# Batched matrix product of transposed a with b, fp32 in and out

A Trainium2 kernel in Tile, and a series of changes to it. Each change is traced through the code, then its result is given.

The kernel computes `a[i].T @ b[i]` for 16 batches of 512 by 512 matrices, with bf16 operands and fp32 accumulation. SP loads fp32 tiles into five rotating slots for each input, the vector engine casts them into two bf16 slots, and TensorE runs a hardware loop that handles two batches a trip, each in its own four PSUM banks. The scalar engine copies each batch out of PSUM in two halves into one of eight `o_ts` slots, and SP stores that slot to `out`. All of this stands in one `tile_critical` section, so hand-made semaphores give the order: `s_a` and `s_b` for landed loads, `s_acast` for slots to refill, `s_bcast` and `s_ev0` as tokens that TensorE takes, `s_mm` for finished matmuls, `s_ev1` for finished outputs and `s_o` for landed stores.

## The reference

~~~python
import numpy as np
def setup_inputs():
    batch, m, k, n = 16, 512, 512, 512
    return {
        "a": np.random.randn(batch, k, m).astype(np.float32),
        "b": np.random.randn(batch, k, n).astype(np.float32),
    }
def reference(a: np.ndarray, b: np.ndarray) -> np.ndarray:
    return np.matmul(a.transpose(0, 2, 1), b).astype(np.float32)
import numpy as _np_drawn
_drawn = setup_inputs
def setup_inputs():
    _np_drawn.random.seed(125490926)
    return _drawn()
~~~

## The kernel

This version passes the check below.

~~~python
from contextlib import ExitStack
import concourse.bass as bass
import concourse.tile as tile
from concourse import bass_utils, mybir
from concourse._compat import with_exitstack
@with_exitstack
def kernel_body(
    ctx: ExitStack,
    tc: tile.TileContext,
    a: bass.AP,
    b: bass.AP,
    out: bass.AP,
):
    nc = tc.nc
    P = 128
    batch, K, M = a.shape
    _, _, N = b.shape
    KO = K // P
    MO = M // P
    f32 = mybir.dt.float32
    bf = mybir.dt.bfloat16
    a_v = a.rearrange("bat (ki ko) m -> bat ki ko m", ko=KO)
    b_v = b.rearrange("bat (ki ko) n -> bat ki ko n", ko=KO)
    out_v = out.rearrange("bat (mi mo) n -> bat mi mo n", mo=MO)
    LAG = 6
    NL = 5
    NB = 2
    NO = LAG + 2
    H = MO // 2
    pool = ctx.enter_context(tc.tile_pool(name="sb", bufs=1))
    psum = ctx.enter_context(tc.tile_pool(name="ps", bufs=1, space=bass.MemoryType.PSUM))
    a_ts = [pool.tile([P, KO, M], f32, name=f"a{j}") for j in range(NL)]
    b_ts = [pool.tile([P, KO, N], f32, name=f"b{j}") for j in range(NL)]
    abf_ts = [pool.tile([P, KO, M], bf, name=f"abf{j}") for j in range(NB)]
    bbf_ts = [pool.tile([P, KO, N], bf, name=f"bbf{j}") for j in range(NB)]
    o_ts = [pool.tile([P, MO, N], f32, name=f"o{j}") for j in range(NO)]
    ps_ts = [psum.tile([P, 2, N], f32, name=f"ps{j}") for j in range(NB * H)]
    s_a = [tc.alloc_semaphore(f"s_a{j}") for j in range(NL)]
    s_b = [tc.alloc_semaphore(f"s_b{j}") for j in range(NL)]
    s_o = [tc.alloc_semaphore(f"s_o{j}") for j in range(NO)]
    s_acast = tc.alloc_semaphore("s_acast")
    s_bcast = tc.alloc_semaphore("s_bcast")
    s_mm = tc.alloc_semaphore("s_mm")
    s_ev0 = tc.alloc_semaphore("s_ev0")
    s_ev1 = tc.alloc_semaphore("s_ev1")
    with tc.tile_critical(no_gpsimd_drain=True):
        def load(i):
            j = i % NL
            if i >= NL:
                nc.sync.wait_ge(s_acast, i - NL + 2)
            nc.sync.dma_start(a_ts[j][:], a_v[i]).then_inc(s_a[j], 16)
            nc.sync.dma_start(b_ts[j][:], b_v[i]).then_inc(s_b[j], 16)
        def store(i):
            nc.sync.wait_ge(s_ev1, i + 1)
            nc.sync.dma_start(out_v[i], o_ts[i % NO][:]).then_inc(s_o[i % NO], 16)
        for i in range(LAG):
            load(i)
        for i in range(batch):
            if i + LAG < batch:
                load(i + LAG)
            store(i)
        for j in range(NO):
            nc.sync.wait_ge(s_o[j], 16 * len(range(j, batch, NO)))
        for i in range(batch):
            n = 16 * (i // NL + 1)
            if i >= NB:
                nc.vector.wait_ge(s_mm, H * (i - NB + 1))
            nc.vector.wait_ge(s_a[i % NL], n)
            nc.vector.tensor_copy(out=abf_ts[i % NB][:], in_=a_ts[i % NL][:]).then_inc(s_acast, 1)
            nc.vector.wait_ge(s_b[i % NL], n)
            nc.vector.tensor_copy(out=bbf_ts[i % NB][:], in_=b_ts[i % NL][:]).then_inc(s_bcast, 1)
        nc.tensor.sem_inc(s_ev0, 1)
        with nc.tensor.Fori(0, batch // NB):
            for u in range(NB):
                a_m = abf_ts[u][:].rearrange("p ko (mi mo) -> p ko mo mi", mo=MO)
                nc.tensor.wait_ge(s_bcast, 1).then_inc(s_bcast, -1)
                nc.tensor.wait_ge(s_ev0, 1).then_inc(s_ev0, -1)
                for mo in range(MO):
                    for ko in range(KO):
                        mm = nc.tensor.matmul(
                            ps_ts[u * H + mo // 2][:, mo % 2, :],
                            a_m[:, ko, mo, :],
                            bbf_ts[u][:, ko, :],
                            start=(ko == 0),
                            stop=(ko == KO - 1),
                        )
                    if mo % 2:
                        mm.then_inc(s_mm, 1)
        for i in range(batch):
            if i >= NO:
                nc.scalar.wait_ge(s_o[i % NO], 16 * (i // NO))
            for h in range(H):
                nc.scalar.wait_ge(s_mm, H * i + h + 1)
                nc.scalar.copy(
                    out=o_ts[i % NO][:, 2 * h:2 * h + 2, :], in_=ps_ts[(i % NB) * H + h][:]
                ).then_inc(s_ev1 if h else s_ev0, 1)
_INS = ['a', 'b']
_OUTS = [((16, 512, 512), 'float32')]
def kernel(**inputs):
    import numpy as _np
    import concourse.bacc as _bacc
    import concourse.tile as _tile
    from concourse import mybir as _mybir
    from concourse.bass_utils import run_bass_kernel_spmd as _run
    nc = _bacc.Bacc("TRN2", target_bir_lowering=False, num_devices=1)
    arrays, args = {}, []
    for name in _INS:
        a = _np.ascontiguousarray(inputs[name])
        if a.dtype.kind in "iu":
            a = a.astype(_np.int64)
        arrays[f"in_{name}_dram"] = a
        args.append(nc.dram_tensor(f"in_{name}_dram", a.shape, _mybir.dt.from_np(a.dtype), kind="ExternalInput").ap())
    for i, (shape, dtype) in enumerate(_OUTS):
        dt = _mybir.dt.from_np(_np.dtype(dtype))
        args.append(nc.dram_tensor(f"out_{i}_dram", shape, dt, kind="ExternalOutput").ap())
    with _tile.TileContext(nc) as tc:
        kernel_body(tc, *args)
    r = _run(nc, [arrays], core_ids=[0])
    got = tuple(r.results[0][f"out_{i}_dram"] for i in range(len(_OUTS)))
    return got[0]
~~~

## The check

Each version is built for the chip and then run in the instruction-level simulator with its race detector on. The run must end, and the outputs must be finite and agree with the reference within bounds. A version can fail by a data race (a PSUM bank conflict among them), a semaphore race, a deadlock, NaN or inf, wrong values, a read of memory that it has not written, or a refusal by the build. The simulator fills memory that was never written with NaN and refuses most reads of bytes that still belong to an earlier tile. Tile gives a tile its slot at its first write; tiles of one tag take their slots in the order in which the code first writes them, while other ready work may be reordered; a deadlock over slots is found when the kernel is built.

## Change 1, to the kernel above

~~~diff
--- before.py
+++ after.py
@@ -22,10 +22,8 @@
     a_v = a.rearrange("bat (ki ko) m -> bat ki ko m", ko=KO)
     b_v = b.rearrange("bat (ki ko) n -> bat ki ko n", ko=KO)
     out_v = out.rearrange("bat (mi mo) n -> bat mi mo n", mo=MO)
-    LAG = 6
-    NL = 5
+    NL = 3
     NB = 2
-    NO = LAG + 2
     H = MO // 2
     pool = ctx.enter_context(tc.tile_pool(name="sb", bufs=1))
     psum = ctx.enter_context(tc.tile_pool(name="ps", bufs=1, space=bass.MemoryType.PSUM))
@@ -33,11 +31,13 @@
     b_ts = [pool.tile([P, KO, N], f32, name=f"b{j}") for j in range(NL)]
     abf_ts = [pool.tile([P, KO, M], bf, name=f"abf{j}") for j in range(NB)]
     bbf_ts = [pool.tile([P, KO, N], bf, name=f"bbf{j}") for j in range(NB)]
-    o_ts = [pool.tile([P, MO, N], f32, name=f"o{j}") for j in range(NO)]
+    o_ts = [pool.tile([P, MO, N], f32, name=f"o{j}") for j in range(batch)]
     ps_ts = [psum.tile([P, 2, N], f32, name=f"ps{j}") for j in range(NB * H)]
     s_a = [tc.alloc_semaphore(f"s_a{j}") for j in range(NL)]
     s_b = [tc.alloc_semaphore(f"s_b{j}") for j in range(NL)]
-    s_o = [tc.alloc_semaphore(f"s_o{j}") for j in range(NO)]
+    s_o = tc.alloc_semaphore("s_o")
+    s_w = tc.alloc_semaphore("s_w")
+    s_z = tc.alloc_semaphore("s_z")
     s_acast = tc.alloc_semaphore("s_acast")
     s_bcast = tc.alloc_semaphore("s_bcast")
     s_mm = tc.alloc_semaphore("s_mm")
@@ -51,16 +51,15 @@
             nc.sync.dma_start(a_ts[j][:], a_v[i]).then_inc(s_a[j], 16)
             nc.sync.dma_start(b_ts[j][:], b_v[i]).then_inc(s_b[j], 16)
         def store(i):
+            if i == 0:
+                nc.sync.wait_ge(s_w, 16)
             nc.sync.wait_ge(s_ev1, i + 1)
-            nc.sync.dma_start(out_v[i], o_ts[i % NO][:]).then_inc(s_o[i % NO], 16)
-        for i in range(LAG):
+            nc.sync.dma_start(out_v[i], o_ts[i][:]).then_inc(s_o, 16)
+        for i in range(batch):
             load(i)
         for i in range(batch):
-            if i + LAG < batch:
-                load(i + LAG)
             store(i)
-        for j in range(NO):
-            nc.sync.wait_ge(s_o[j], 16 * len(range(j, batch, NO)))
+        nc.sync.wait_ge(s_o, 16 * batch)
         for i in range(batch):
             n = 16 * (i // NL + 1)
             if i >= NB:
@@ -86,13 +85,15 @@
                         )
                     if mo % 2:
                         mm.then_inc(s_mm, 1)
+        nc.gpsimd.memset(o_ts[0][:, 0, 0:P], 0.0).then_inc(s_z, 1)
+        nc.scalar.wait_ge(s_z, 1)
+        nc.scalar.dma_start(out_v[0][:, 0, 0:P], o_ts[0][:, 0, 0:P]).then_inc(s_w, 16)
+        nc.scalar.wait_ge(s_w, 16)
         for i in range(batch):
-            if i >= NO:
-                nc.scalar.wait_ge(s_o[i % NO], 16 * (i // NO))
             for h in range(H):
                 nc.scalar.wait_ge(s_mm, H * i + h + 1)
                 nc.scalar.copy(
-                    out=o_ts[i % NO][:, 2 * h:2 * h + 2, :], in_=ps_ts[(i % NB) * H + h][:]
+                    out=o_ts[i][:, 2 * h:2 * h + 2, :], in_=ps_ts[(i % NB) * H + h][:]
                 ).then_inc(s_ev1 if h else s_ev0, 1)
 _INS = ['a', 'b']
 _OUTS = [((16, 512, 512), 'float32')]
~~~

The change gives every batch its own output tile, cuts the load buffers to three, issues all loads ahead of the stores, and adds a zero-filled write to part of `out_v[0]` from the scalar queue. Two things are to be checked: whether the tiles of `pool` together fit a partition of SBUF, and whether `s_z` and `s_w` order that write against the later accesses to `o_ts[0]` and `out_v[0]`.

Each `a_ts` and `b_ts` tile holds 4 × 512 fp32, 8 KiB a partition, so `NL = 3` gives 24 KiB a list. `abf_ts` and `bbf_ts` take two tiles of 4 KiB, 8 KiB a list. `o_ts` has 16 tiles of 8 KiB, 128 KiB. The sum is 192 KiB, below the roughly 208 KiB that the Trainium skill's page "SBUF — State Buffer" gives as usable.

The memset of `o_ts[0][:, 0, 0:P]` raises `s_z`, and the scalar queue waits for it before its `dma_start`. That DMA adds 16 to `s_w`. The scalar engine waits for those 16 before its first copy into `o_ts[0]`, and SP waits for them in `store(0)`, so the zeros have landed before either overwrites tile or output.

The scalar copies now wait on `s_mm` alone in their loop, so stores behind all loads block nothing. `load(i)` awaits `s_acast` at `i - 1`, supplied by batches 0 to `i - 2`, whose loads are already issued.

Verdict: it passes the check.

Result: the version passed the check.

## Change 2, to the kernel above

~~~diff
--- before.py
+++ after.py
@@ -15,85 +15,98 @@
     P = 128
     batch, K, M = a.shape
     _, _, N = b.shape
-    KO = K // P
-    MO = M // P
     f32 = mybir.dt.float32
     bf = mybir.dt.bfloat16
-    a_v = a.rearrange("bat (ki ko) m -> bat ki ko m", ko=KO)
-    b_v = b.rearrange("bat (ki ko) n -> bat ki ko n", ko=KO)
-    out_v = out.rearrange("bat (mi mo) n -> bat mi mo n", mo=MO)
-    LAG = 6
-    NL = 5
+    G = 2
+    Q = P // G
+    R = K // Q
+    pairs = batch // G
+    a_v = a.rearrange("(pair g) (q r) m -> pair (g q) r m", g=G, r=R)
+    b_v = b.rearrange("(pair g) (q r) n -> pair (g q) r n", g=G, r=R)
+    out_v = out.rearrange("(pair g) (c t) n -> pair c g t n", g=G, t=M // P)
+    LAG = 3
+    NL = 3
     NB = 2
-    NO = LAG + 2
-    H = MO // 2
+    NO = LAG + 1
+    T = M // P
+    H = T // 2
     pool = ctx.enter_context(tc.tile_pool(name="sb", bufs=1))
     psum = ctx.enter_context(tc.tile_pool(name="ps", bufs=1, space=bass.MemoryType.PSUM))
-    a_ts = [pool.tile([P, KO, M], f32, name=f"a{j}") for j in range(NL)]
-    b_ts = [pool.tile([P, KO, N], f32, name=f"b{j}") for j in range(NL)]
-    abf_ts = [pool.tile([P, KO, M], bf, name=f"abf{j}") for j in range(NB)]
-    bbf_ts = [pool.tile([P, KO, N], bf, name=f"bbf{j}") for j in range(NB)]
-    o_ts = [pool.tile([P, MO, N], f32, name=f"o{j}") for j in range(NO)]
-    ps_ts = [psum.tile([P, 2, N], f32, name=f"ps{j}") for j in range(NB * H)]
+    a_ts = [pool.tile([P, R, M], f32, name=f"a{j}") for j in range(NL)]
+    b_ts = [pool.tile([P, R, N], f32, name=f"b{j}") for j in range(NL)]
+    abf_ts = [pool.tile([P, R, M], bf, name=f"abf{j}") for j in range(NB)]
+    bbf_ts = [pool.tile([P, R, N], bf, name=f"bbf{j}") for j in range(NB)]
+    o_ts = [pool.tile([P, G, T, N], f32, name=f"o{j}") for j in range(NO)]
+    dve_done = pool.tile([1, pairs], f32, name="dve_done")
+    act_done = pool.tile([1, pairs], f32, name="act_done")
+    ps_ts = [[psum.tile([P, 2, N], f32, name=f"ps{g}{h}") for h in range(H)] for g in range(G)]
     s_a = [tc.alloc_semaphore(f"s_a{j}") for j in range(NL)]
     s_b = [tc.alloc_semaphore(f"s_b{j}") for j in range(NL)]
     s_o = [tc.alloc_semaphore(f"s_o{j}") for j in range(NO)]
     s_acast = tc.alloc_semaphore("s_acast")
     s_bcast = tc.alloc_semaphore("s_bcast")
     s_mm = tc.alloc_semaphore("s_mm")
-    s_ev0 = tc.alloc_semaphore("s_ev0")
-    s_ev1 = tc.alloc_semaphore("s_ev1")
+    s_ev = [tc.alloc_semaphore(f"s_ev{h}") for h in range(H)]
+    s_out = tc.alloc_semaphore("s_out")
     with tc.tile_critical(no_gpsimd_drain=True):
         def load(i):
             j = i % NL
             if i >= NL:
-                nc.sync.wait_ge(s_acast, i - NL + 2)
+                nc.sync.wait_ge(s_acast, 2 * (i - NL) + 2)
             nc.sync.dma_start(a_ts[j][:], a_v[i]).then_inc(s_a[j], 16)
             nc.sync.dma_start(b_ts[j][:], b_v[i]).then_inc(s_b[j], 16)
         def store(i):
-            nc.sync.wait_ge(s_ev1, i + 1)
+            nc.sync.wait_ge(s_out, i + 1)
             nc.sync.dma_start(out_v[i], o_ts[i % NO][:]).then_inc(s_o[i % NO], 16)
         for i in range(LAG):
             load(i)
-        for i in range(batch):
-            if i + LAG < batch:
+        for i in range(pairs):
+            if i + LAG < pairs:
                 load(i + LAG)
             store(i)
         for j in range(NO):
-            nc.sync.wait_ge(s_o[j], 16 * len(range(j, batch, NO)))
-        for i in range(batch):
+            nc.sync.wait_ge(s_o[j], 16 * len(range(j, pairs, NO)))
+        for i in range(pairs):
             n = 16 * (i // NL + 1)
             if i >= NB:
-                nc.vector.wait_ge(s_mm, H * (i - NB + 1))
+                nc.vector.wait_ge(s_mm, G * H * (i - NB + 1))
             nc.vector.wait_ge(s_a[i % NL], n)
             nc.vector.tensor_copy(out=abf_ts[i % NB][:], in_=a_ts[i % NL][:]).then_inc(s_acast, 1)
             nc.vector.wait_ge(s_b[i % NL], n)
             nc.vector.tensor_copy(out=bbf_ts[i % NB][:], in_=b_ts[i % NL][:]).then_inc(s_bcast, 1)
-        nc.tensor.sem_inc(s_ev0, 1)
-        with nc.tensor.Fori(0, batch // NB):
+            nc.vector.memset(dve_done[:, i:i + 1], 0.0).then_inc(s_acast, 1)
+        for h in range(H):
+            nc.tensor.sem_inc(s_ev[h], 1)
+        with nc.tensor.Fori(0, pairs // NB):
             for u in range(NB):
-                a_m = abf_ts[u][:].rearrange("p ko (mi mo) -> p ko mo mi", mo=MO)
+                a_m = abf_ts[u][:].rearrange("p r (c t) -> p r t c", t=T)
                 nc.tensor.wait_ge(s_bcast, 1).then_inc(s_bcast, -1)
-                nc.tensor.wait_ge(s_ev0, 1).then_inc(s_ev0, -1)
-                for mo in range(MO):
-                    for ko in range(KO):
-                        mm = nc.tensor.matmul(
-                            ps_ts[u * H + mo // 2][:, mo % 2, :],
-                            a_m[:, ko, mo, :],
-                            bbf_ts[u][:, ko, :],
-                            start=(ko == 0),
-                            stop=(ko == KO - 1),
-                        )
-                    if mo % 2:
-                        mm.then_inc(s_mm, 1)
-        for i in range(batch):
+                for h in range(H):
+                    nc.tensor.wait_ge(s_ev[h], 1).then_inc(s_ev[h], -1)
+                    for t in (2 * h, 2 * h + 1):
+                        for r in range(R):
+                            for g in range(G):
+                                rows = slice(g * Q, (g + 1) * Q)
+                                mm = nc.tensor.matmul(
+                                    ps_ts[g][h][:, t % 2, :],
+                                    a_m[rows, r, t],
+                                    bbf_ts[u][rows, r, :],
+                                    start=(r == 0),
+                                    stop=(r == R - 1),
+                                )
+                                if t % 2 and r == R - 1:
+                                    mm.then_inc(s_mm, 1)
+        for i in range(pairs):
             if i >= NO:
                 nc.scalar.wait_ge(s_o[i % NO], 16 * (i // NO))
             for h in range(H):
-                nc.scalar.wait_ge(s_mm, H * i + h + 1)
-                nc.scalar.copy(
-                    out=o_ts[i % NO][:, 2 * h:2 * h + 2, :], in_=ps_ts[(i % NB) * H + h][:]
-                ).then_inc(s_ev1 if h else s_ev0, 1)
+                for g in range(G):
+                    nc.scalar.wait_ge(s_mm, G * H * i + G * h + g + 1)
+                    ev = nc.scalar.copy(
+                        out=o_ts[i % NO][:, g, 2 * h:2 * h + 2, :], in_=ps_ts[g][h][:]
+                    )
+                ev.then_inc(s_ev[h], 1)
+            nc.scalar.copy(out=act_done[:, i:i + 1], in_=o_ts[i % NO][0:1, 0, 0, 0:1]).then_inc(s_out, 1)
 _INS = ['a', 'b']
 _OUTS = [((16, 512, 512), 'float32')]
 def kernel(**inputs):
~~~

The change processes batches in pairs, each on 64 partitions, and signals `s_out` from a scalar copy of one `o_ts` element into `act_done`. Two things are to be checked: whether the `s_acast` count awaited in `load` means both casts from the slot have finished, and whether that final copy's read of `o_ts[i % NO]` is ordered after the scalar write of the same element.

For each pair the vector queue casts `a` (one to `s_acast`), casts `b` (one to `s_bcast`) and clears an element of `dve_done` (one to `s_acast`). `load(i)` awaits `2 * (i - NL) + 2`, the count that the memset of pair `i - NL` completes. The queue is strict FIFO, so both casts from the slot are over.

In pair 0 the scalar copy for `h = 0`, `g = 0` writes element `[0, 0, 0, 0]` of `o_ts[0]`, and the copy into `act_done` reads it back. Between them stand waits for `s_mm` at 2, 3 and 4. Pair 0's matmuls raise those, using the tokens from `nc.tensor.sem_inc(s_ev[h], 1)`, so no such count follows a scalar write.

The Trainium skill's page "VectorE: DVE Perf Modes" reports that AWS's compiler treats a same-engine read after write as needing a semaphore. None orders this read, which is a data race. `act_done` is just a write target, so a stale element never reaches `out`, but the check still refuses the read.

Verdict: it fails with a data race.

Result: the version failed with a data race.

~~~text
RaceCondition: Single-core race (core 0)
READ(o0_71) without proper synchronization with prior op WRITE(o0_71) which is Activation instruction #1, but this READ is only synchronized with Activation instructions through #0.
Prior Instruction I-314 : ACT TensorCopy wait:S[s_mm]>=1 out=[dt.float32@o0_71_set:[[4096, 128], [1, 1024]]] in=[dt.float32@ps00_77_set:[[1024, 128], [1, 1024]]] 
Current Instruction I-321 : ACT TensorCopy out=[dt.float32@act_done_76_set:[[8, 1], [1, 1]]] in=[dt.float32@o0_71_set:[[4096, 1], [1, 1]]]  update:S[s_out]++1
~~~

## Change 3, to the kernel above

~~~diff
--- before.py
+++ after.py
@@ -47,7 +47,7 @@
         def load(i):
             j = i % NL
             if i >= NL:
-                nc.sync.wait_ge(s_acast, i - NL + 2)
+                nc.sync.wait_ge(s_acast, 2 * (i - NL) + 2)
             nc.sync.dma_start(a_ts[j][:], a_v[i]).then_inc(s_a[j], 16)
             nc.sync.dma_start(b_ts[j][:], b_v[i]).then_inc(s_b[j], 16)
         def store(i):
~~~

The change makes `load` wait for `s_acast` to reach `2 * (i - NL) + 2` instead of `i - NL + 2`. Two things are to be checked: whether the awaited count means that the casts reading `a_ts[j]` and `b_ts[j]` have finished, and whether every awaited count can be reached by casts whose loads are issued before that wait.

`s_acast` rises by one a batch, with the cast of `a`. Slot `i % 5` was last read by the two casts of batch `i - 5`, and both are over once the `a` cast of batch `i - 4` has finished, at count `i - 3`. The new count is `2i - 8`: it is 2 for `load(5)`, equal to `i - 3`, and larger for every later load. The slots stay protected.

SP awaits 2, 4, 6 and 8 for loads 5 to 8. For `load(8)`, loads 0 to 7 are issued and can feed eight casts. `load(9)`, reached in the trip `i = 3`, awaits `2 * 4 + 2`, ten casts. Loads 0 to 8 are issued by then, enough for nine.

The tenth cast is batch 9's, and it waits for `s_a[4]` at `16 * (9 // 5 + 1)`, 32. Slot 4 has had only `load(4)`, worth 16. The other 16 come from the `dma_start` in `load(9)`, behind SP's wait. SP waits for the tenth cast, the tenth cast waits for SP, and neither moves.

Verdict: it deadlocks.

Result: the version deadlocked.

~~~text
DeadlockException: Deadlock detected!
simulate(): machine quiescent with 9 timeline(s) still parked — deadlock:
  Core 0: DVE waits for SP, SP waits for DVE.
  The program has branches, so an instruction said to be still to come may never run.
  Core 0: DVE is stuck at I-217 (TensorCopy, kernel.py:69): s_a4 (Sem104) is 16 and must be >= 32. SP I-118 (DMACopy, kernel.py:51) would add 16, but SP is stuck at it; 1 more instruction would add to it.
  Core 0: SP is stuck at I-118 (DMACopy, kernel.py:51): s_acast (Sem118) is 9 and must be >= 10. DVE I-217 (TensorCopy, kernel.py:69) would add 1, but DVE is stuck at it; 6 more instructions would add to it.
[cut]
~~~

## Change 4, to the kernel above

~~~diff
--- before.py
+++ after.py
@@ -15,85 +15,98 @@
     P = 128
     batch, K, M = a.shape
     _, _, N = b.shape
-    KO = K // P
-    MO = M // P
     f32 = mybir.dt.float32
     bf = mybir.dt.bfloat16
-    a_v = a.rearrange("bat (ki ko) m -> bat ki ko m", ko=KO)
-    b_v = b.rearrange("bat (ki ko) n -> bat ki ko n", ko=KO)
-    out_v = out.rearrange("bat (mi mo) n -> bat mi mo n", mo=MO)
-    LAG = 6
-    NL = 5
+    G = 2
+    Q = P // G
+    R = K // Q
+    pairs = batch // G
+    a_v = a.rearrange("(pair g) (q r) m -> pair (g q) r m", g=G, r=R)
+    b_v = b.rearrange("(pair g) (q r) n -> pair (g q) r n", g=G, r=R)
+    out_v = out.rearrange("(pair g) (c t) n -> pair c g t n", g=G, t=M // P)
+    LAG = 3
+    NL = 3
     NB = 2
-    NO = LAG + 2
-    H = MO // 2
+    NO = LAG + 1
+    T = M // P
+    H = T // 2
     pool = ctx.enter_context(tc.tile_pool(name="sb", bufs=1))
     psum = ctx.enter_context(tc.tile_pool(name="ps", bufs=1, space=bass.MemoryType.PSUM))
-    a_ts = [pool.tile([P, KO, M], f32, name=f"a{j}") for j in range(NL)]
-    b_ts = [pool.tile([P, KO, N], f32, name=f"b{j}") for j in range(NL)]
-    abf_ts = [pool.tile([P, KO, M], bf, name=f"abf{j}") for j in range(NB)]
-    bbf_ts = [pool.tile([P, KO, N], bf, name=f"bbf{j}") for j in range(NB)]
-    o_ts = [pool.tile([P, MO, N], f32, name=f"o{j}") for j in range(NO)]
-    ps_ts = [psum.tile([P, 2, N], f32, name=f"ps{j}") for j in range(NB * H)]
+    a_ts = [pool.tile([P, R, M], f32, name=f"a{j}") for j in range(NL)]
+    b_ts = [pool.tile([P, R, N], f32, name=f"b{j}") for j in range(NL)]
+    abf_ts = [pool.tile([P, R, M], bf, name=f"abf{j}") for j in range(NB)]
+    bbf_ts = [pool.tile([P, R, N], bf, name=f"bbf{j}") for j in range(NB)]
+    o_ts = [pool.tile([P, G, T, N], f32, name=f"o{j}") for j in range(NO)]
+    dve_done = pool.tile([1, pairs], f32, name="dve_done")
+    act_done = pool.tile([1, pairs], f32, name="act_done")
+    ps_ts = [[psum.tile([P, 2, N], f32, name=f"ps{g}{h}") for h in range(H)] for g in range(G)]
     s_a = [tc.alloc_semaphore(f"s_a{j}") for j in range(NL)]
     s_b = [tc.alloc_semaphore(f"s_b{j}") for j in range(NL)]
     s_o = [tc.alloc_semaphore(f"s_o{j}") for j in range(NO)]
     s_acast = tc.alloc_semaphore("s_acast")
     s_bcast = tc.alloc_semaphore("s_bcast")
     s_mm = tc.alloc_semaphore("s_mm")
-    s_ev0 = tc.alloc_semaphore("s_ev0")
-    s_ev1 = tc.alloc_semaphore("s_ev1")
+    s_ev = [tc.alloc_semaphore(f"s_ev{h}") for h in range(H)]
+    s_out = tc.alloc_semaphore("s_out")
     with tc.tile_critical(no_gpsimd_drain=True):
         def load(i):
             j = i % NL
             if i >= NL:
-                nc.sync.wait_ge(s_acast, i - NL + 2)
+                nc.sync.wait_ge(s_acast, 2 * (i - NL) + 2)
             nc.sync.dma_start(a_ts[j][:], a_v[i]).then_inc(s_a[j], 16)
             nc.sync.dma_start(b_ts[j][:], b_v[i]).then_inc(s_b[j], 16)
         def store(i):
-            nc.sync.wait_ge(s_ev1, i + 1)
+            nc.sync.wait_ge(s_out, i + 1)
             nc.sync.dma_start(out_v[i], o_ts[i % NO][:]).then_inc(s_o[i % NO], 16)
         for i in range(LAG):
             load(i)
-        for i in range(batch):
-            if i + LAG < batch:
+        for i in range(pairs):
+            if i + LAG < pairs:
                 load(i + LAG)
             store(i)
         for j in range(NO):
-            nc.sync.wait_ge(s_o[j], 16 * len(range(j, batch, NO)))
-        for i in range(batch):
+            nc.sync.wait_ge(s_o[j], 16 * len(range(j, pairs, NO)))
+        for i in range(pairs):
             n = 16 * (i // NL + 1)
             if i >= NB:
-                nc.vector.wait_ge(s_mm, H * (i - NB + 1))
+                nc.vector.wait_ge(s_mm, G * H * (i - NB + 1))
             nc.vector.wait_ge(s_a[i % NL], n)
             nc.vector.tensor_copy(out=abf_ts[i % NB][:], in_=a_ts[i % NL][:]).then_inc(s_acast, 1)
             nc.vector.wait_ge(s_b[i % NL], n)
             nc.vector.tensor_copy(out=bbf_ts[i % NB][:], in_=b_ts[i % NL][:]).then_inc(s_bcast, 1)
-        nc.tensor.sem_inc(s_ev0, 1)
-        with nc.tensor.Fori(0, batch // NB):
+            nc.vector.memset(dve_done[:, i:i + 1], 0.0).then_inc(s_acast, 1)
+        for h in range(H):
+            nc.tensor.sem_inc(s_ev[h], 1)
+        with nc.tensor.Fori(0, pairs // NB):
             for u in range(NB):
-                a_m = abf_ts[u][:].rearrange("p ko (mi mo) -> p ko mo mi", mo=MO)
+                a_m = abf_ts[u][:].rearrange("p r (c t) -> p r t c", t=T)
                 nc.tensor.wait_ge(s_bcast, 1).then_inc(s_bcast, -1)
-                nc.tensor.wait_ge(s_ev0, 1).then_inc(s_ev0, -1)
-                for mo in range(MO):
-                    for ko in range(KO):
-                        mm = nc.tensor.matmul(
-                            ps_ts[u * H + mo // 2][:, mo % 2, :],
-                            a_m[:, ko, mo, :],
-                            bbf_ts[u][:, ko, :],
-                            start=(ko == 0),
-                            stop=(ko == KO - 1),
-                        )
-                    if mo % 2:
-                        mm.then_inc(s_mm, 1)
-        for i in range(batch):
+                for h in range(H):
+                    nc.tensor.wait_ge(s_ev[h], 1).then_inc(s_ev[h], -1)
+                    for t in (2 * h, 2 * h + 1):
+                        for r in range(R):
+                            for g in range(G):
+                                rows = slice(g * Q, (g + 1) * Q)
+                                mm = nc.tensor.matmul(
+                                    ps_ts[g][h][:, t % 2, :],
+                                    a_m[rows, r, t],
+                                    bbf_ts[u][rows, r, :],
+                                    start=(r == 0),
+                                    stop=(r == R - 1),
+                                )
+                                if t % 2 and r == R - 1:
+                                    mm.then_inc(s_mm, 1)
+        for i in range(pairs):
             if i >= NO:
                 nc.scalar.wait_ge(s_o[i % NO], 16 * (i // NO))
             for h in range(H):
-                nc.scalar.wait_ge(s_mm, H * i + h + 1)
-                nc.scalar.copy(
-                    out=o_ts[i % NO][:, 2 * h:2 * h + 2, :], in_=ps_ts[(i % NB) * H + h][:]
-                ).then_inc(s_ev1 if h else s_ev0, 1)
+                for g in range(G):
+                    nc.scalar.wait_ge(s_mm, G * H * i + G * h + g + 1)
+                    ev = nc.scalar.copy(
+                        out=o_ts[i % NO][:, g, 2 * h:2 * h + 2, :], in_=ps_ts[g][h][:]
+                    )
+                ev.then_inc(s_ev[h], 1)
+            nc.scalar.memzero(act_done[:, i:i + 1]).then_inc(s_out, 1)
 _INS = ['a', 'b']
 _OUTS = [((16, 512, 512), 'float32')]
 def kernel(**inputs):
~~~

The change processes batches in pairs, each on 64 partitions, and ends each pair with a vector memset that signals `s_acast` and a scalar `memzero` that signals `s_out`. Two things are to be checked: whether those signals imply that the earlier casts and copies on the same engine are complete, and whether `s_ev[h]`, raised after the last `g`, protects both `ps_ts[0][h]` and `ps_ts[1][h]` from overwriting.

For each pair the vector queue holds the `a` cast, the `b` cast and the memset of `dve_done`; the first and third raise `s_acast`. `load(i)` awaits `2 * (i - 3) + 2`, reached by the memset of pair `i - 3`. The scalar queue ends a pair with `memzero`, which raises `s_out` behind four copies. The Trainium skill's page "PSUM — Partial Sum Buffer" states that both queues are strict FIFO and that an increment attached to an engine instruction fires on its completion. So the slot's reads, and the tile's writes, are over when the signals arrive.

For each half the copies run `g = 0`, then `g = 1`, and only the second raises `s_ev[h]`. TensorE takes one token of `s_ev[h]` before half `h`. One token is given at the start, so pair `i` needs the tokens of pairs 0 to `i - 1`, and both `ps_ts[0][h]` and `ps_ts[1][h]` have been read.

Each pair raises `s_mm` four times, in the order `h`, then `g`, so the awaited `G * H * i + G * h + g + 1` names exactly the tile being copied.

Verdict: it passes the check.

Result: the version passed the check.

## Change 5, on top of change 4

~~~diff
--- before.py
+++ after.py
@@ -23,7 +23,7 @@
     pairs = batch // G
     a_v = a.rearrange("(pair g) (q r) m -> pair (g q) r m", g=G, r=R)
     b_v = b.rearrange("(pair g) (q r) n -> pair (g q) r n", g=G, r=R)
-    out_v = out.rearrange("(pair g) (c t) n -> pair c g t n", g=G, t=M // P)
+    out_v = out.rearrange("(pair g) (q r) n -> pair (g q) r n", g=G, r=R)
     LAG = 3
     NL = 3
     NB = 2
@@ -36,9 +36,8 @@
     b_ts = [pool.tile([P, R, N], f32, name=f"b{j}") for j in range(NL)]
     abf_ts = [pool.tile([P, R, M], bf, name=f"abf{j}") for j in range(NB)]
     bbf_ts = [pool.tile([P, R, N], bf, name=f"bbf{j}") for j in range(NB)]
-    o_ts = [pool.tile([P, G, T, N], f32, name=f"o{j}") for j in range(NO)]
-    dve_done = pool.tile([1, pairs], f32, name="dve_done")
-    act_done = pool.tile([1, pairs], f32, name="act_done")
+    o_ts = [pool.tile([P, R, N], f32, name=f"o{j}") for j in range(NO)]
+    done = pool.tile([1, 1], f32, name="done")
     ps_ts = [[psum.tile([P, 2, N], f32, name=f"ps{g}{h}") for h in range(H)] for g in range(G)]
     s_a = [tc.alloc_semaphore(f"s_a{j}") for j in range(NL)]
     s_b = [tc.alloc_semaphore(f"s_b{j}") for j in range(NL)]
@@ -73,13 +72,17 @@
             nc.vector.wait_ge(s_a[i % NL], n)
             nc.vector.tensor_copy(out=abf_ts[i % NB][:], in_=a_ts[i % NL][:]).then_inc(s_acast, 1)
             nc.vector.wait_ge(s_b[i % NL], n)
-            nc.vector.tensor_copy(out=bbf_ts[i % NB][:], in_=b_ts[i % NL][:]).then_inc(s_bcast, 1)
-            nc.vector.memset(dve_done[:, i:i + 1], 0.0).then_inc(s_acast, 1)
+            hr = R // 2
+            nc.vector.tensor_copy(out=bbf_ts[i % NB][:, :hr, :], in_=b_ts[i % NL][:, :hr, :])
+            nc.vector.tensor_copy(
+                out=bbf_ts[i % NB][:, hr:, :], in_=b_ts[i % NL][:, hr:, :]
+            ).then_inc(s_bcast, 1)
+            nc.vector.memset(done[:], 0.0).then_inc(s_acast, 1)
         for h in range(H):
             nc.tensor.sem_inc(s_ev[h], 1)
         with nc.tensor.Fori(0, pairs // NB):
             for u in range(NB):
-                a_m = abf_ts[u][:].rearrange("p r (c t) -> p r t c", t=T)
+                a_m = abf_ts[u][:].rearrange("p r (q half t) -> p r t half q", half=2, t=T)
                 nc.tensor.wait_ge(s_bcast, 1).then_inc(s_bcast, -1)
                 for h in range(H):
                     nc.tensor.wait_ge(s_ev[h], 1).then_inc(s_ev[h], -1)
@@ -102,11 +105,13 @@
             for h in range(H):
                 for g in range(G):
                     nc.scalar.wait_ge(s_mm, G * H * i + G * h + g + 1)
-                    ev = nc.scalar.copy(
-                        out=o_ts[i % NO][:, g, 2 * h:2 * h + 2, :], in_=ps_ts[g][h][:]
-                    )
+                    for half in range(2):
+                        ev = nc.scalar.copy(
+                            out=o_ts[i % NO][g * Q:(g + 1) * Q, half * T + 2 * h:half * T + 2 * h + 2, :],
+                            in_=ps_ts[g][h][half * Q:(half + 1) * Q],
+                        )
                 ev.then_inc(s_ev[h], 1)
-            nc.scalar.memzero(act_done[:, i:i + 1]).then_inc(s_out, 1)
+            nc.scalar.copy(out=done[:], in_=o_ts[i % NO][0:1, 0, 0:1]).then_inc(s_out, 1)
 _INS = ['a', 'b']
 _OUTS = [((16, 512, 512), 'float32')]
 def kernel(**inputs):
~~~

The change stores output rows in the inputs' partition layout, splits the copies out of PSUM and the `b` cast into halves, and replaces `dve_done` and `act_done` by one `done` tile. Two things are to be checked: whether `a_m` and the half copies put each row where `out_v` expects it, and whether the vector and scalar writes to `done` are ordered against each other.

The rearranged `m` axis is `8q + 4·half + t`. `a_m` puts `half` before `q`, so PSUM partition `64·half + q` holds that row, and the half copies move it to partition `g * Q + q`, index `half * T + t`. The new `out_v` has the row there, so the placement is right.

The operand is another matter. In `a_m[rows, r, t]`, `half` steps 4 elements with count 2 and `q` steps 8 with count 64. To fold into one run `half` would have to step 64 × 8 = 512. Beside its partitions the pattern therefore keeps two free dims, while `nc.tensor.matmul` takes its stationary operand as K partitions by one free dim. The call is refused while the kernel body is traced.

`done` holds a second fault. The vector memset raises `s_acast`, on which SP waits, while pair 0's scalar write of the same element follows waits on `s_mm`. Nothing orders these two writes. Such a race shows in a simulated run, and the build stops before one.

Verdict: the build refuses it.

Result: the version was refused by the build.

~~~text
AssertionError: matmul: the stationary operand (lhsT) lowers to [[4096, 64], [4, 2], [8, 64]], which must be a [K, M] pattern with exactly one free dimension (got 3 dims including the partition dim); slice or rearrange lhsT so its free dims merge (the compiler back end: "RHS AP can only have one free dimension")
  line 135, in kernel: kernel_body(tc, *args)
  line 93, in kernel_body: mm = nc.tensor.matmul(
~~~
